# A change to a kernel

A Trainium2 kernel in raw Bass. Each change is traced through the code before it is run; then its result is given, and at the end why.

## The inputs

From the reference program:

~~~python
D_MODEL = 1024
BATCH = 1
SEQ = 1024
DEPTH = 2
GRID_W = 64
CTX_LEN = 256
N_MIXERS = 3
N_MOD = 6
EPS = 1e-6
F32 = jnp.float32
GLA_HEADS = 4
GLA_DK = D_MODEL // 2
GLA_DV = D_MODEL
GLA_HK = GLA_DK // GLA_HEADS
GLA_HV = GLA_DV // GLA_HEADS
GLA_GATE_RANK = 16
GLA_TAU = 16.0
GLA_CHUNK = 64
GLA_IN = 2 * GLA_DK + 2 * GLA_DV
MLA_HEADS = 8
MLA_NOPE = 128
MLA_ROPE = 64
MLA_QK = MLA_NOPE + MLA_ROPE
MLA_V = 128
MLA_Q_RANK = 256
MLA_KV_RANK = 128
MLA_IN = MLA_Q_RANK + MLA_KV_RANK + MLA_ROPE
MLA_QBLOCK = 128
ROPE_THETA = 10000.0
SSM_INNER = 2 * D_MODEL
SSM_HEADDIM = 64
SSM_HEADS = SSM_INNER // SSM_HEADDIM
SSM_STATE = 128
SSM_GROUPS = 4
SSM_CONV = 3
SSM_CHUNK = 64
SSM_BC = SSM_GROUPS * SSM_STATE
SSM_XBC = SSM_INNER + 2 * SSM_BC
SSM_IN = SSM_INNER + SSM_XBC + 2 * SSM_HEADS
FFN_HIDDEN = 2816
FFN_CONV = 3
N_GLA = len(range(0, DEPTH, N_MIXERS))
N_MLA = len(range(1, DEPTH, N_MIXERS))
N_SSM = len(range(2, DEPTH, N_MIXERS))
~~~

The reference program's inputs, by name, type and shape:

~~~text
x: float32 [1, 1024, 1024]
c: float32 [1, 1024]
ctx: float32 [1, 256, 1024]
c_ctx: float32 [1024]
ada_w: float32 [2, 1024, 6144]
ada_b: float32 [2, 6144]
norm_mix_w: float32 [2, 1024]
norm_ffn_w: float32 [2, 1024]
ffn_w_up: float32 [2, 1024, 5632]
ffn_conv_w: float32 [2, 3, 5632]
ffn_conv_b: float32 [2, 5632]
ffn_w_down: float32 [2, 2816, 1024]
gla_w_in: float32 [1, 1024, 3072]
gla_w_g1: float32 [1, 2, 1024, 16]
gla_w_g2: float32 [1, 2, 16, 512]
gla_b_g: float32 [1, 2, 512]
gla_norm_w: float32 [1, 256]
gla_w_out: float32 [1, 1024, 1024]
mla_w_in: float32 [1, 1024, 448]
mla_q_a_norm: float32 [1, 256]
mla_w_uq: float32 [1, 256, 1536]
mla_kv_a_norm: float32 [1, 128]
mla_w_ukv: float32 [1, 128, 2048]
mla_q_norm: float32 [1, 192]
mla_k_norm: float32 [1, 192]
mla_w_out: float32 [1, 1024, 1024]
ssm_w_in: float32 [0, 1024, 5184]
ssm_conv_w: float32 [0, 3, 3072]
ssm_conv_b: float32 [0, 3072]
ssm_dt_bias: float32 [0, 2, 32]
ssm_a_log: float32 [0, 2, 32]
ssm_d: float32 [0, 32]
ssm_norm_w: float32 [0, 2048]
ssm_w_out: float32 [0, 2048, 1024]
~~~

## The kernel

This version passes the check below. Parts that the changes do not touch are left out, as marked.

~~~python
# ... lines 1 to 3 stand in the diff
from concourse import mybir
F32 = mybir.dt.float32
F32R = mybir.dt.float32r
ACT = mybir.ActivationFunctionType
ALU = mybir.AluOpType
AX = mybir.AxisListType
P = 128
D = 1024
KD = D // P
CTX, SEQ = 256, 1024
T = CTX + SEQ
NT = T // P
EPS = 1e-6
BANK = 512
KB = 1024
GH, GDK, GDV = 4, 128, 256
# ... lines 20 to 29 left out
ALL = ((0, 256), (256, 512), (768, 512))
LATENT = ((CTX, 512), (CTX + 512, 512))
BOTH_SEQ = ((0, CTX, 1), (CTX, T, 0))
LATENT_SEQ = ((CTX, T, 0),)
def lead(groups):
    return BANK - groups[0][1]
def split_passes(w_hi, w_lo, x_hi, x_lo):
    return ((w_hi, x_hi), (w_hi, x_lo), (w_lo, x_hi))
class Chip:
    def __init__(self, nc, ctx):
        self.nc, self.ctx, self.n = nc, ctx, 0
        self.stage_sems = []
        self.ps = ctx.enter_context(nc.psum_tensor("ps", [P, 8, BANK], F32))
        self.psf = self.ps[:, :, :].rearrange("p b n -> p (b n)")
        self.total = self.at("squares_total", 218, [P, T])
    def at(self, name, kb, shape, dt=F32):
        self.n += 1
        return self.nc.alloc_sbuf_tensor_at(f"{name}_{self.n}", shape, dt, offset=int(kb * KB))
    def sem(self, name):
        self.n += 1
        self.stage_sems.append(self.nc.alloc_semaphore(name=f"{name}_{self.n}"))
        return self.stage_sems[-1]
    @contextmanager
    def stage(self):
        with self.nc.Block() as block:
            yield block
        self.nc.clear_and_free_semaphores(self.stage_sems)
        self.nc.all_engine_barrier()
# ... lines 58 to 203 stand in the diff
    wide = c.at("wide", kb, [P, 2, T])
    full = c.at("full", kb + 10, [P, 2, T])
    summing = total is None
    if summing:
        total = c.at("total", kb + 20, [P, T])
    rstd = c.at("rstd", kb + 25, [P, T])
    gain = c.at("gain", 20.75, [P, KD, 2])
    gain_set, squared, added, summed, logged, rstd_set, scaled, shifted, hi_set, lo_set = c.sems(
        "gain_set", "squared", "added", "summed", "logged", "rstd_set", "scaled", "shifted",
        "hi_set", "lo_set")
    base = layer * 48 + which * 24
    groups = ALL if first == 0 else LATENT
    pad = lead(groups)
    @block.scalar
    def _(act):
        act.preload_act_table_set("natural_log_exp_and_others")
# ... lines 220 to 227 stand in the diff
        act.activation(rstd[:, span], total[:, span], ACT.Exp, scale=-0.5).then_inc(rstd_set, 1)
        act.wait_ge(gain_set, 1)
        for k in range(KD):
            act.wait_ge(scaled, k + 1)
            if k >= 2:
                act.wait_ge(lo_set, k - 1)
            for a, b, j in seqs:
                act.activation(full[:, k % 2, a:b], wide[:, k % 2, a:b], ACT.Identity,
                               scale=gain[:, k, j:j + 1],
                               bias=c.mod[:, base + k, j:j + 1]).then_inc(shifted, 1)
            act.wait_ge(shifted, len(seqs) * (k + 1))
# ... lines 239 to 248 stand in the diff
            else:
                dve.wait_ge(added, k)
                dve.tensor_tensor(total[:, span], total[:, span], wide[:, k % 2, span],
                                  ALU.add).then_inc(added, 1)
        def scale(k):
            if k >= 2:
                dve.wait_ge(shifted, len(seqs) * (k - 1))
            dve.tensor_tensor(wide[:, k % 2, span], x[:, k, span], rstd[:, span],
                              ALU.mult).then_inc(scaled, 1)
        dve.wait_ge(rstd_set, 1)
        scale(0)
        for k in range(KD):
            if k + 1 < KD:
                scale(k + 1)
            dve.wait_ge(hi_set, k + 1)
            dve.tensor_tensor(h_lo[:, k, span], full[:, k % 2, span],
# ... lines 265 to 270 stand in the diff
            mm = pe.matmul(c.psf[:, pad + t - first:pad + t - first + m], c.ones[:, :], total[:, t:t + m],
                           start=True, stop=True)
# ... lines 273 to 279 stand in the diff
    hi_set, split, done, read, squared, summed = c.sems(
        "w_hi_set", "w_split", "tile_done", "tile_read", "squared", "squares_added")
    copied = [c.sem(f"copied{s}") for s in range(2)]
    span = slice(groups[0][0], T)
    w_in = [c.sem(f"w_in{s}") for s in range(2)]
# ... lines 285 to 290 stand in the diff
                sp.dma_start(raw[:, s, :, :], w_d[i * 2 + s]).then_inc(w_in[s], 16)
        if beside is not None and on == "scalar":
            sp.dma_start(*beside).then_inc(copied[0], 16)
            sp.wait_ge(copied[0], 16)
    @block.gpsimd
    def _(pool):
        pool.sem_inc(split, 2)
        with pool.Fori(0, tiles // 2, 1) as i:
            for s in range(2):
                pool.wait_ge(w_in[s], (i + 1) * 16)
                pool.wait_ge(done, i * 2 + s + 1)
                pool.nop(nofuse=True)
                pool.tensor_scalar(w_hi[:, s, :, :], raw[:, s, :, :], 1.0, 1.0, ALU.mult,
                                   ALU.mult).then_inc(hi_set, 1)
                pool.wait_ge(hi_set, i * 2 + s + 1)
                pool.tensor_tensor(w_lo[:, s, :, :], raw[:, s, :, :],
                                   w_hi[:, s, :, :].bitcast(F32), ALU.subtract).then_inc(split, 1)
    @block.tensor
    def _(pe):
        pe.sem_inc(done, 2)
        def product(s, k, at, t, m):
            for a, b in split_passes(w_hi, w_lo, x_hi, x_lo):
                mm = pe.matmul(c.psf[:, at:at + m], a[:, s, k, :], b[:, k, t:t + m],
                               start=(k == 0 and a is w_hi and b is x_hi), stop=(k == kt - 1 and a is w_lo))
            return mm
        if ready is not None:
            pe.wait_ge(split, 4)
            for k in range(kt):
                pe.wait_ge(ready, k + 1)
                for s in range(2):
                    for t, m in groups:
                        mm = product(s, k, 3 * s * BANK + pad + t - groups[0][0], t, m)
                    if k == kt - 1:
                        mm.then_inc(done, 1)
        if tokens is not None:
            turn, finished, value = tokens
            def share(g, work):
                t, m = groups[g]
                for s, k in work:
                    mm = product(s, k, 3 * s * BANK + pad + t, t, m)
                    if g == len(groups) - 1 and k == kt - 1:
                        mm.then_inc(done, 1)
# ... lines 333 to 335 left out
            pe.wait_ge(split, 4)
# ... lines 337 to 346 left out
        with pe.Fori(0 if ready is None and tokens is None else 1, tiles // 2, 1) as i:
            for s in range(2):
                pe.wait_ge(split, i * 2 + s + 3)
# ... lines 350 to 353 left out
                mm.then_inc(done, 1)
    if beside is not None and on == "vector":
        @block.scalar
        def _(act):
# ... lines 358 to 362 left out
            if squares is not None:
                x, sq, _ = squares
                with act.Fori(0, tiles // 2, 1) as i:
                    for s in range(2):
# ... lines 367 to 369 left out
                        act.activation(sq[:, s, span].unsqueeze(1), x[:, bass.ds(m, 1), span],
                                       ACT.Square).then_inc(squared, 1)
    @engine_of(block, on)
    def _(eng):
        eng.sem_inc(read, 2)
        def tile(i, s):
            eng.wait_ge(done, i * 2 + s + 3)
            if beside is not None and on == "vector":
                eng.wait_ge(copied[s], (i + 1) * 16)
            evacuate(eng, i * 2 + s, c.psf[:, 3 * s * BANK + pad:3 * s * BANK + pad + n]).then_inc(read, 1)
# ... lines 380 to 383 left out
        else:
            _, sq, total = squares
            def add(m, slot):
                eng.wait_ge(squared, m + 1)
                eng.wait_ge(summed, m + 2)
                eng.tensor_tensor(total[:, span], total[:, span], sq[:, slot, span], ALU.add
                                  ).then_inc(summed, 1)
            eng.sem_inc(summed, 1)
            eng.memset(total[:, span], 0.0).then_inc(summed, 1)
# ... lines 393 to 404 left out
def gla_low_rank(c, block, wg1_d, h_hi, h_lo, g1, kb, psum_read):
    nc, pad = c.nc, lead(ALL)
    raw = c.at("wg1", kb, [P, KD, 64])
    w_hi = c.at("wg1_hi", kb + 2, [P, KD, 64], F32R)
    w_lo = c.at("wg1_lo", kb + 4, [P, KD, 64], F32R)
    w_in, hi_set, split, done, ones_set, read = c.sems("wg1_in", "wg1_hi_set", "wg1_split", "g1_done",
                                                       "g1_ones", "g1_read")
    @block.sync
    def _(sp):
        sp.dma_start(raw[:, :, :], wg1_d).then_inc(w_in, 16)
    @block.gpsimd
    def _(pool):
        pool.memset(g1[:, :], 1.0).then_inc(ones_set, 1)
        pool.wait_ge(w_in, 16)
        pool.tensor_scalar(w_hi[:, :, :], raw[:, :, :], 1.0, 1.0, ALU.mult, ALU.mult).then_inc(hi_set, 1)
        pool.wait_ge(hi_set, 1)
        pool.tensor_tensor(w_lo[:, :, :], raw[:, :, :], w_hi[:, :, :].bitcast(F32),
                           ALU.subtract).then_inc(split, 1)
    @block.tensor
    def _(pe):
        pe.wait_ge(split, 1)
        pe.wait_ge(*psum_read)
        for t, m in ALL:
            for k in range(KD):
                for a, b in split_passes(w_hi, w_lo, h_hi, h_lo):
                    mm = pe.matmul(c.psf[0:64, pad + t:pad + t + m], a[:, k, :], b[:, k, t:t + m],
                                   start=(k == 0 and a is w_hi and b is h_hi),
                                   stop=(k == KD - 1 and a is w_lo))
        mm.then_inc(done, 1)
    @block.scalar
    def _(act):
        act.wait_ge(done, 1)
# ... lines 437 to 446 stand in the diff
    hi_set, split, done, read = c.sems("wvr_hi_set", "wvr_split", "vr_done", "vr_read")
# ... lines 448 to 459 stand in the diff
            with pool.Fori(0, tiles // 2, 1) as i:
                for s in range(2):
                    pool.wait_ge(w_in[s], (i + 1) * 16)
                    pool.wait_ge(done, i * (2 * NT) + s * NT + 1)
                    pool.nop(nofuse=True)
                    pool.tensor_scalar(w_hi[:, s, :, :], raw[:, s, :, :], 1.0, 1.0, ALU.mult,
                                       ALU.mult).then_inc(hi_set, 1)
                    pool.wait_ge(hi_set, i * 2 + s + 1)
                    pool.tensor_tensor(w_lo[:, s, :, :], raw[:, s, :, :],
                                       w_hi[:, s, :, :].bitcast(F32), ALU.subtract).then_inc(split, 1)
        @block.tensor
        def _(pe):
            pe.sem_inc(done, NT + 1)
            with pe.Fori(0, tiles // 2, 1) as i:
                for s in range(2):
                    pe.wait_ge(split, i * 2 + s + 3)
                    for t in range(NT):
                        u = s * NT + t
                        pe.wait_ge(read, i * (2 * NT) + u + 1)
                        for k in range(KD):
                            for a, b in split_passes(h_hi, h_lo, w_hi, w_lo):
                                mm = pe.matmul(c.ps[:, u % RING, 0:W], a[:, k, t * P:(t + 1) * P],
                                               b[:, s, k, :], start=(k == 0 and a is h_hi and b is w_hi),
                                               stop=(k == KD - 1 and a is h_lo))
                        mm.then_inc(done, 1)
        @block.scalar
        def _(act):
            act.sem_inc(read, RING)
            for q in range(RING):
                act.sem_inc(stored[q], 16)
            def evacuate(i, function):
                for u in range(2 * NT):
                    q = u % RING
                    act.wait_ge(done, i * (2 * NT) + u + NT + 2)
                    act.wait_ge(stored[q], (i * (2 * NT // RING) + u // RING + 1) * 16)
                    act.activation(out[:, q, :], c.ps[:, q, 0:W], function).then_inc(read, 1)
# ... lines 496 to 502 left out
            for q in range(RING):
                act.wait_ge(stored[q], (2 * NT // RING * (tiles // 2) + 1) * 16)
def gla_scan(c, qk, v, o, g1, tree_d, mask_d, w2_d, vr_d):
# ... lines 506 to 535 left out
    def ends(s):
# ... lines 537 to 547 left out
        def _(sp):
            for dst, src in ((tree_raw[:, :], tree_d), (mask[:, :, :], mask_d), (w2[:, :], w2_d)):
                sp.dma_start(dst, src).then_inc(small, 16)
            sp.dma_start(v[:, :, :], vr_d[:, :, 0:D].rearrange("t p n -> p t n")).then_inc(v_in, 16)
# ... lines 552 to 795 left out
def gla_finish(c, block, o, y_hi, y_lo, gnorm_d, vr_d):
# ... lines 797 to 800 left out
    junk = c.at("squares", 143, [P, GH, GDV])
    r = c.at("r", 147, [P, 2, D])
    y = c.at("y", 155, [P, 2, D])
    small, squared, logged, rs_set, normed, gated, turned, hi_set, lo_set = c.sems(
        "small", "squared", "logged", "rs_set", "normed", "gated", "y_turned", "y_hi_set", "y_lo_set")
    r_in = [c.sem(f"r_in{s}") for s in range(2)]
    def tiles(eng, ahead, behind):
# ... lines 808 to 817 left out
    def _(sp):
        sp.dma_start(gnorm[:, :], gnorm_d.broadcast_to([P, GDV])).then_inc(small, 16)
    @block.scalar
    def _(act):
# ... lines 822 to 837 left out
        def high(i, s):
            t = i * 2 + s
            for half in range(2):
                act.wait_ge(turned, t * 2 + (half + 5))
                act.activation(y_hi[:, 4 * half:4 * half + 4, bass.ds(t * P, P)],
                               c.ps[:, 6 + half, :].rearrange("p (k t) -> p k t", t=P),
                               ACT.Copy).then_inc(hi_set, 1)
        tiles(act, sums, high)
    @block.vector
    def _(dve):
# ... lines 848 to 863 left out
        def low(i, s):
            t = i * 2 + s
            for half in range(2):
                at = slice(4 * half, 4 * half + 4)
                dve.wait_ge(hi_set, t * 2 + (half + 1))
                dve.tensor_tensor(y_lo[:, at, bass.ds(t * P, P)],
                                  c.ps[:, 6 + half, :].rearrange("p (k t) -> p k t", t=P),
                                  y_hi[:, at, bass.ds(t * P, P)].bitcast(F32), ALU.subtract
                                  ).then_inc(lo_set, 1)
        tiles(dve, norm, low)
    def turn(pe, t):
        if t == 0:
            pe.sem_inc(turned, 4)
        pe.wait_ge(gated, t + 3)
        for half in range(2):
            pe.wait_ge(lo_set, t * 2 + (half + 1))
            for k in range(4):
                at = (4 * half + k) * P
                mm = pe.transpose(c.ps[:, 6 + half, k * P:(k + 1) * P], y[:, t % 2, at:at + P], c.ident[:, :])
            mm.then_inc(turned, 1)
    return turn, lo_set, 2
def ffn(c, block, layer, h_hi, h_lo, resid, groups, seqs, wup_d, conv_d, wdn_d, out_d, ready):
    nc = c.nc
    first = groups[0][0]
    n = T - first
    span = slice(first, T)
    pad, G = lead(groups), len(groups)
# ... lines 891 to 908 left out
    cond = {t: j for a, b, j in seqs for t, _ in groups if a <= t < b}
# ... lines 910 to 916 left out
    def tiles(eng, body):
# ... lines 918 to 923 left out
    def _(sp):
        sp.dma_start(cw[:, :], conv_d).then_inc(small, 16)
        with sp.Fori(0, FT, 1) as f:
            for half in range(2):
                sp.wait_ge(up_split, f * 2 + half + 1)
                sp.dma_start(up_raw[:, half, :, :], wup_d[f * 2 + half]).then_inc(up_in[half], 16)
            sp.wait_ge(dn_split, f + 1)
            sp.dma_start(dn_raw[:, :], wdn_d[f]).then_inc(dn_in, 16)
        if out_d is not None:
            for m in range(KD):
                sp.wait_ge(added, (FT - 1) * ND + G * (m + 1) + 2)
                sp.dma_start(out_d[:, m, :], resid[:, m, CTX:T]).then_inc(stored, 16)
            sp.wait_ge(stored, 16 * KD)
# ... lines 937 to 1015 left out
    def _(act):
        act.wait_ge(small, 16)
        def centre(f, half):
            act.wait_ge(up_done, f * 2 + (half + 3))
            act.activation(y[:, half, span], u(half), ACT.Identity,
                           scale=cw[:, bass.ds(f * 8 + (half * 4 + 1), 1)],
                           bias=cw[:, bass.ds(f * 8 + (half * 4 + 3), 1)]).then_inc(centred, 1)
# ... lines 1023 to 1034 left out
    def _(dve):
        dve.sem_inc(u_read, 2)
        dve.sem_inc(added, 2)
        dve.sem_inc(lo_set, 1)
        dve.wait_ge(small, 16)
        C = 2 * len(seqs)
        def convolve(f, half):
# ... lines 1042 to 1048 left out
            for q, (a, b, _) in enumerate(seqs):
                dve.wait_ge(tap, f * (2 * len(seqs)) + (half * len(seqs) + q + 1))
# ... lines 1051 to 1057 left out
        def add(f, j):
            m, (t, w) = j // G, groups[j % G]
            if j == 0:
                dve.wait_ge(added, f * ND + 2)
# ... lines 1062 to 1065 left out
            ).then_inc(added, 1)
        def body(dve, f, s, with_down):
# ... lines 1068 to 1080 left out
            dve.tensor_tensor(y[:, 0, span], y[:, 0, span], y[:, 1, span], ALU.mult).then_inc(mult_set, 1)
            dve.wait_ge(hi_set, f + 1)
            dve.tensor_tensor(act_lo[:, s, span], y[:, 0, span], act_hi[:, s, span].bitcast(F32),
                              ALU.subtract).then_inc(lo_set, 1)
        tiles(dve, body)
        for j in range(ND):
            add(FT - 1, j)
def load_store(c, pairs):
    done = c.sem("copied")
    with c.stage() as block:
        @block.sync
        def _(sp):
            for dst, src in pairs:
                sp.dma_start(dst, src).then_inc(done, 16)
            sp.wait_ge(done, 16 * len(pairs))
def gla_layer(c, a, x0):
    h_hi = c.at("h0_hi", 101, [P, KD, T], F32R)
    h_lo = c.at("h0_lo", 141, [P, KD, T], F32R)
    qk = c.at("qk", 21, [P, 2 * GH, T])
    g1 = c.at("g1", 213, [64, T])
# ... lines 1101 to 1111 stand in the diff
    y_hi = c.at("y_hi", 21, [P, KD, T], F32R)
    y_lo = c.at("y_lo", 61, [P, KD, T], F32R)
    resid = c.at("resid", 141, [P, KD, T])
    with c.stage() as block:
        tokens = gla_finish(c, block, o, y_hi, y_lo, a["gnorm"], a["vr"])
        add_projection(c, block, a["wgo"], y_hi, y_lo, resid, ALL, BOTH_SEQ, 0, 181, (resid[:, :, :], a["xT"]),
                       c.total, tokens=tokens)
    return resid
def add_projection(c, block, w_d, y_hi, y_lo, resid, groups, seqs, layer, kb, load, total, ready=None,
                   tokens=None):
    first = groups[0][0]
    added = c.sem("resid_added")
    sq = c.at("resid_sq", kb + 3 * KD, [P, 2, T])
    def evacuate(dve, m, ps):
        for a, b, j in seqs:
            r = resid[:, bass.ds(m, 1), a:b]
# ... lines 1128 to 1130 left out
            if b < T:
                last.then_inc(added, 1)
        return last
    project(c, block, w_d, KD, KD, y_hi, y_lo, groups, kb, evacuate, on="vector", beside=load,
            squares=(resid, sq, total), ready=ready, tokens=tokens)
def ffn_layer(c, a, layer, resid, first, out_d=None):
    groups, seqs = (ALL, BOTH_SEQ) if first == 0 else (LATENT, LATENT_SEQ)
    h_hi = c.at("hf_hi", 21, [P, KD, T], F32R)
    h_lo = c.at("hf_lo", 61, [P, KD, T], F32R)
    with c.stage() as block:
        ready = normalise(c, block, layer, 1, resid, h_hi, h_lo, 101, first, seqs, c.total)
# ... lines 1142 to 1144 left out
def mla_latents(c, a, raw, cq_hi, cq_lo, ckv, ckv_hi, ckv_lo, k_pe, pe_sq, rope, norms, half):
    nc = c.nc
    sq = c.at("sq", 21, [P, 4, T])
    total = c.at("total", 41, [P, 2, T])
    rstd = c.at("rstd", 51, [P, 2, T])
    full = c.at("full", 61, [P, 2, T])
    turn = c.at("turn", 71, [P, T])
# ... lines 1152 to 1154 left out
    small, squared, summed, logged, rstd_set, full_set, hi_set, lo_set, rotated, folded, copied = c.sems(
# ... lines 1156 to 1159 left out
    with c.stage() as block:
        @block.sync
        def _(sp):
            for dst, src in ((qa[:, :], a["qa"]), (kva[:, :], a["kva"]), (norms[:, 0:2], a["qn"]),
                             (norms[:, 2:4], a["kn"]), (half[:, :], a["eye"][2]), (fold[:, :], a["eye"][3]),
                             (rope[:, :], a["rope"])):
                sp.dma_start(dst, src).then_inc(small, 16)
        @block.scalar
        def _(act):
            for j in range(4):
                act.activation(sq[:, j, :], raw[:, j, :], ACT.Square).then_inc(squared, 1)
            for n, (at, width) in enumerate(((A, Q_RANK), (B, P))):
                act.wait_ge(summed, n + 1)
                act.activation(total[:, n, :], c.psf[:, at:at + T], ACT.Ln, scale=1.0 / width,
                               bias=c.eps[:, :]).then_inc(logged, 1)
            for n in range(2):
                act.wait_ge(logged, n + 1)
                act.activation(rstd[:, n, :], total[:, n, :], ACT.Exp, scale=-0.5).then_inc(rstd_set, 1)
            act.wait_ge(summed, 3)
            act.activation(pe_sq[:, :], c.psf[:, A:A + T], ACT.Copy).then_inc(copied, 1)
            act.wait_ge(folded, 1)
            act.activation(k_pe[:, :], c.psf[:, B:B + T], ACT.Copy).then_inc(copied, 1)
# ... lines 1182 to 1220 left out
        def _(pool):
            for j in range(3):
                pool.wait_ge(full_set, j + 1)
                dst, src = (cq_hi[:, j, :], full[:, j, lat]) if j < 2 else (ckv_hi[:, :], ckv[:, :])
                pool.tensor_scalar(dst, src, 1.0, 1.0, ALU.mult, ALU.mult).then_inc(hi_set, 1)
# ... lines 1226 to 1233 left out
def attention(c, a, cq_hi, cq_lo, ckv, ckv_hi, ckv_lo, k_pe, pe_sq, rope, norms, o2):
# ... lines 1235 to 1249 left out
    sq = c.at("k_sq", 176, [P, T])
# ... lines 1251 to 1267 left out
    (s_done, max_set, neg_set, p_set, inv_set, normed, turned, pth_set, ptl_set, pv_done, o_set) = c.sems(
        "s_done", "max_set", "neg_set", "p_set", "inv_set", "normed", "turned", "pth_set", "ptl_set",
        "pv_done", "o_set")
# ... lines 1271 to 1289 left out
        def _(sp):
            sp.dma_start(wkv[:, :], a["wukv"][0]).then_inc(wkv_in, 16)
            sp.dma_start(wq[:, :, :], a["wuq"][0]).then_inc(wq_in, 16)
            with sp.Fori(0, MH - 1, 1) as h:
                sp.wait_ge(piece_done, h * NP + NP)
                sp.wait_ge(w_split, h * 2 + 2)
                sp.dma_start(wkv[:, :], a["wukv"][h + 1]).then_inc(wkv_in, 16)
                sp.dma_start(wq[:, :, :], a["wuq"][h + 1]).then_inc(wq_in, 16)
# ... lines 1298 to 1619 left out
def mla_layer(c, a, resid):
    h_hi = c.at("h1_hi", 21, [P, KD, T], F32R)
    h_lo = c.at("h1_lo", 61, [P, KD, T], F32R)
    raw = c.at("latents", 101, [P, 4, T])
    def keep(act, m, ps):
        return act.activation(raw[:, bass.ds(m, 1), :], ps.unsqueeze(1), ACT.Copy)
    with c.stage() as block:
        ready = normalise(c, block, 1, 0, resid, h_hi, h_lo, 101, 0, BOTH_SEQ)
# ... lines 1628 to 1644 left out
    with c.stage() as block:
        ready = split_outputs(c, block, o2, y_hi, y_lo)
        add_projection(c, block, a["wmo"], y_hi, y_lo, resid, LATENT, LATENT_SEQ, 1, 181,
                       (resid[:, :, CTX:T], a["spill"]), c.total, ready)
def split_outputs(c, block, o2, y_hi, y_lo):
    hi_set, lo_set = c.sems("y_hi_set", "y_lo_set")
    @block.scalar
    def _(act):
        for k in range(MH):
            act.activation(y_hi[:, k, CTX:T], o2[:, k, :], ACT.Copy).then_inc(hi_set, 1)
    @block.vector
    def _(dve):
        for k in range(MH):
            dve.wait_ge(hi_set, k + 1)
            dve.tensor_tensor(y_lo[:, k, CTX:T], o2[:, k, :], y_hi[:, k, CTX:T].bitcast(F32), ALU.subtract
                              ).then_inc(lo_set, 1)
    return lo_set
def build(nc, a, out):
# ... lines 1663 to 1669 stand in the diff
        ffn_layer(c, a, 1, resid, CTX, out)
def tree_constants():
    t = np.arange(P)
    tree = np.zeros((2, P, NBLK, P), np.float32)
    mask = np.zeros((2, P, CUM, P), np.float32)
    for level in range(LEVELS):
        size = P >> level
        middle = t // size * size + size // 2 - 1
        low, high = np.minimum(t, middle), np.maximum(t, middle)
        tree[0, :, level, :] = (t[:, None] > low) & (t[:, None] <= high)
        mask[0, :, level, :] = ((t[:, None] // size == t[None] // size)
                                & (t[:, None] <= middle[:, None]) & (t[None] > middle[None]))
    mask[0, :, DIAG, :] = np.eye(P)
# ... lines 1683 to 1688 left out
def rope_table():
    n = ROPE // 4
    inv = np.float32(10000.0) ** (-np.arange(n, dtype=np.float32) / np.float32(n))
    at = np.arange(SEQ)
    ang = np.concatenate([(at // 64)[:, None].astype(np.float32) * inv,
                          (at % 64)[:, None].astype(np.float32) * inv], axis=1)
    cos, sin = np.cos(ang).T, np.sin(ang).T
    table = np.zeros((P, T), np.float32)
    table[:ROPE, :CTX] = 1.0
    table[:ROPE, CTX:] = np.concatenate([cos, cos])
    table[ROPE:, CTX:] = np.concatenate([-sin, sin])
    return table
def tiles_of(w, width):
    k, m = w.shape
    return np.ascontiguousarray(w.reshape(k // P, P, m // width, width).transpose(2, 1, 0, 3))
def columns(v):
    return np.ascontiguousarray(v.reshape(-1, P).T)
def swapped(a):
    h = a.shape[-1] // 2
    return np.concatenate([a, a[..., h:], a[..., :h]], axis=-1)
def lay_out(i):
    i = {k: np.asarray(v) for k, v in i.items()}
# ... lines 1711 to 1718 stand in the diff
    half = np.zeros((P, P), np.float32)
    half[:ROPE] = 1.0
    fold = np.tile(np.eye(ROPE, dtype=np.float32), (2, 2))
    a["eye"] = np.stack([np.ones((P, P), np.float32), np.eye(P, dtype=np.float32), half, fold])
    w = i["gla_w_in"][0]
    dk = GH * GDK
    a["wqk"] = tiles_of(w[:, :2 * dk], P)
    a["wvr"] = tiles_of(w[:, 2 * dk:], 256)
    g1 = np.zeros((D, 64), np.float32)
    w2 = np.zeros((64, dk), np.float32)
    for d in range(2):
        g1[:, 32 * d:32 * d + RANK] = i["gla_w_g1"][0, d]
        w2[32 * d:32 * d + RANK] = i["gla_w_g2"][0, d]
        w2[32 * d + RANK] = i["gla_b_g"][0, d]
    a["wg1"] = tiles_of(g1, 64)[0]
# ... lines 1734 to 1758 left out
def kernel(**inputs):
# ... lines 1760 to 1763 left out
    drams = {k: nc.dram_tensor(f"in_{k}", v.shape, F32, kind="ExternalInput").ap()
             for k, v in arrays.items()}
    drams["vr"] = nc.dram_tensor("vr", (NT, P, 2 * D), F32).ap()
    drams["spill"] = nc.dram_tensor("spill", (P, KD, SEQ), F32).ap()
# ... lines 1768 to 1772 left out
~~~

## The check

Each version is built for the chip and then run in the instruction-level simulator with its race detector on. The run must end, and the outputs must be finite and agree with the reference within bounds. A version can fail by a data race, a semaphore race, a deadlock, NaN or inf, wrong values, a read of memory that it has not written, or a refusal by the build. The simulator fills memory that was never written with NaN and refuses most reads of bytes that still belong to an earlier tile. The race detector takes semaphore waits and drains, with what follows from them, as order. Queue order serves between TensorE's matmuls and transposes, except in the row-tile case below; on another engine it does not order a compute instruction's write after an earlier compute instruction's read, whatever the distance. It also counts as data races, when nothing orders them, two engines on one PSUM bank and 32-partition quadrant, reads included; two matmuls from different row tiles of one tiling mode into one bank and quadrant; and two Pool instructions in which different Q7 cores both read or both write the same 16 partitions, the cores being counted from each operand's start partition. A wait on an engine's compute instruction covers its earlier compute instructions. Most reads of SBUF or PSUM bytes last written under another tensor's name are refused, padding included.

## Change 1, to the kernel above

~~~diff
--- before.py
+++ after.py
@@ -1,3 +1,4 @@
+import itertools
 from contextlib import ExitStack, contextmanager
 import numpy as np
 import concourse.bass as bass
@@ -58,146 +59,87 @@
         self.stage_sems = []
     def sems(self, *names):
         return [self.sem(n) for n in names]
-def modulation(c, cT_d, adaw_d, adab_d, normw_d, ones_d, x, x_d, total):
-    nc, N, R = c.nc, 24, 3
-    c.mod = c.at("mod", 17, [P, 96, 2])
-    c.normw = c.at("normw", 17.75, [P, 4, KD])
-    c.ones = c.at("ones", 18, [P, P])
-    c.ident = c.at("ident", 18.5, [P, P])
-    c.eps = c.at("eps", 19, [P, 1])
-    c.q_scale = c.at("q_scale", 20.5, [P, 2 * GH])
-    bias = c.at("adab", 61, [P, 96])
-    cond = c.at("cond", 62, [P, KD, 2])
-    act_cond = c.at("act_cond", 63, [P, KD, 2])
-    row = c.at("row", 64, [2, R, BANK])
-    cond_hi = c.at("cond_hi", 63.25, [P, KD, 2], F32R)
-    cond_lo = c.at("cond_lo", 63.5, [P, KD, 2], F32R)
-    w = c.at("adaw", 70, [P, R, KD, BANK])
-    w_hi = c.at("adaw_hi", 118, [P, R, KD, BANK], F32R)
-    w_lo = c.at("adaw_lo", 166, [P, R, KD, BANK], F32R)
-    small, cond_ready, rows, row_copied, turned, mod_ready, eps_set = c.sems(
-        "small", "cond_ready", "rows", "row_copied", "turned", "mod_ready", "eps_set")
-    w_in = [c.sem(f"adaw_in{s}") for s in range(R)]
-    sq = c.at("x_sq", 214, [P, BANK])
-    x_in, squared, summed, cond_set, w_hi_set, w_split = c.sems(
-        "x_in", "squared", "squares_added", "cond_set", "adaw_hi_set", "adaw_split")
-    HALF = KD // 2
-    with c.stage() as block:
+class Modulation:
+    FIRST, REST0 = 16, 32
+    def __init__(self, c, adaw_d):
+        self.c, self.adaw_d = c, adaw_d
+        c.mod = c.at("mod", 17, [P, 96, 2])
+        c.normw = c.at("normw", 17.75, [P, 4, KD])
+        c.ones = c.at("ones", 18, [P, P])
+        c.ident = c.at("ident", 18.5, [P, P])
+        c.eps = c.at("eps", 19, [P, 1])
+        c.q_scale = c.at("q_scale", 20.5, [P, 2 * GH])
+        self.cond = c.at("cond", 91, [P, 2, D])
+        self.bias = c.at("adab", 99, [P, 96])
+    def dot(self, dve, w, n, j, junk):
+        return dve.tensor_tensor_reduce(junk, w, self.cond[:, j, :], 1.0, self.bias[:, n:n + 1],
+                                        ALU.mult, ALU.add, self.c.mod[:, n, j:j + 1])
+    def first(self, block, x, x_d, cond_d, adab_d, normw_d, ones_d):
+        c = self.c
+        raw = c.at("adaw_first", 101, [P, self.FIRST, D])
+        junk = c.at("adaw_product", 211, [P, 2, D])
+        bias_in, cond_in, consts_in, cond_set, mod_set, eps_set = c.sems(
+            "adab_in", "cond_in", "consts_in", "cond_set", "mod_set", "eps_set")
+        x_in = [c.sem(f"x_in{k}") for k in range(KD)]
+        w_in = [c.sem(f"adaw_in{n}") for n in range(self.FIRST)]
         @block.sync
         def _(sp):
-            for dst, src in ((cond[:, :, :], cT_d), (bias[:, :], adab_d), (c.normw[:, :, :], normw_d),
-                             (c.ones[:, :], ones_d[0]), (c.ident[:, :], ones_d[1])):
-                sp.dma_start(dst, src).then_inc(small, 16)
-            with sp.Fori(0, N // R, 1) as i:
-                for s in range(R):
-                    sp.wait_ge(w_split, i * (2 * R) + 2 * s + 2)
-                    sp.dma_start(w[:, s, :, :], adaw_d[i * R + s]).then_inc(w_in[s], 16)
+            sp.dma_start(self.cond[:, :, :], cond_d.broadcast_to([P, 2, D])).then_inc(cond_in, 16)
+            sp.dma_start(self.bias[:, :], adab_d).then_inc(bias_in, 16)
+            for n in range(self.FIRST):
+                sp.dma_start(raw[:, n, :], self.adaw_d[n]).then_inc(w_in[n], 16)
         @block.scalar
         def _(act):
-            act.wait_ge(small, 80)
-            act.activation(act_cond[:, :, :], cond[:, :, :], ACT.Silu).then_inc(cond_ready, 1)
-            act.wait_ge(cond_ready, 1)
-            act.activation(cond_hi[:, :, :], act_cond[:, :, :], ACT.Copy).then_inc(cond_set, 1)
-            def high(i, s):
-                act.wait_ge(w_in[s], (i + 1) * 16)
-                act.wait_ge(rows, i * R + s + 1)
-                for k in (0, HALF):
-                    act.activation(w_hi[:, s, k:k + HALF, :], w[:, s, k:k + HALF, :], ACT.Copy
-                                   ).then_inc(w_hi_set, 1)
-            def copy(i, s):
-                act.wait_ge(rows, i * R + s + R + 1)
-                act.activation(row[:, s, :], c.ps[0:2, s, :], ACT.Copy).then_inc(row_copied, 1)
-            for s in range(R):
-                high(0, s)
-                if s:
-                    copy(0, s - 1)
-                else:
-                    act.dma_start(x[:, :, :], x_d).then_inc(x_in, 16)
-            with act.Fori(1, N // R, 1) as i:
-                for s in range(R):
-                    high(i, s)
-                    copy(i - 1, R - 1) if s == 0 else copy(i, s - 1)
-            copy(N // R - 1, R - 1)
-        @block.gpsimd
-        def _(pool):
-            pool.memset(total[:, :], 0.0).then_inc(summed, 1)
-            pool.wait_ge(x_in, 16)
-            n = 0
             for k in range(KD):
-                for t, m in ALL:
-                    pool.wait_ge(summed, n + 1)
-                    pool.tensor_tensor(sq[:, 0:m], x[:, k, t:t + m], x[:, k, t:t + m], ALU.mult
-                                       ).then_inc(squared, 1)
-                    pool.wait_ge(squared, n + 1)
-                    pool.tensor_tensor(total[:, t:t + m], total[:, t:t + m], sq[:, 0:m], ALU.add
-                                       ).then_inc(summed, 1)
-                    n += 1
-        @block.tensor
-        def _(pe):
-            pe.sem_inc(rows, R)
-            pe.wait_ge(cond_set, 2)
-            def product(i, s):
-                pe.wait_ge(mod_ready, i * R + s + 1)
-                for k in range(KD):
-                    if k % HALF == 0:
-                        pe.wait_ge(w_split, i * (2 * R) + (2 * s + 1 + k // HALF + 2 * R))
-                    for a, b in split_passes(cond_hi, cond_lo, w_hi, w_lo):
-                        mm = pe.matmul(c.ps[0:2, s, :], a[:, k, :], b[:, s, k, :],
-                                       start=(k == 0 and a is cond_hi and b is w_hi),
-                                       stop=(k == KD - 1 and a is cond_lo))
-                mm.then_inc(rows, 1)
-            def turn(i, s):
-                pe.wait_ge(row_copied, i * R + s + 1)
-                pe.nop(nofuse=True)
-                for j in range(4):
-                    mm = pe.transpose(c.ps[:, 3 + s, 2 * j:2 * j + 2],
-                                      row[:, s, j * P:(j + 1) * P], c.ident[0:2, 0:2])
-                mm.then_inc(turned, 1)
-            for s in range(R):
-                product(0, s)
-                if s:
-                    turn(0, s - 1)
-            with pe.Fori(1, N // R, 1) as i:
-                for s in range(R):
-                    product(i, s)
-                    turn(i - 1, R - 1) if s == 0 else turn(i, s - 1)
-            turn(N // R - 1, R - 1)
+                act.dma_start(x[:, k, :], x_d[:, k, :]).then_inc(x_in[k], 16)
+                if k == 0:
+                    for dst, src in ((c.ones[:, :], ones_d[0]), (c.normw[:, :, :], normw_d),
+                                     (c.ident[:, :], ones_d[1])):
+                        act.dma_start(dst, src).then_inc(consts_in, 16)
+            act.wait_ge(cond_in, 16)
+            act.activation(self.cond[:, :, :], self.cond[:, :, :], ACT.Silu).then_inc(cond_set, 1)
         @block.vector
         def _(dve):
             dve.memset(c.eps[:, :], EPS).then_inc(eps_set, 1)
             dve.memset(c.q_scale[:, 0:GH], GDK ** -0.5).then_inc(eps_set, 1)
             dve.memset(c.q_scale[:, GH:2 * GH], 1.0).then_inc(eps_set, 1)
-            dve.sem_inc(mod_ready, R)
-            dve.sem_inc(w_split, 2 * R)
-            dve.wait_ge(small, 80)
+            dve.wait_ge(bias_in, 16)
             dve.wait_ge(cond_set, 1)
-            dve.tensor_tensor(cond_lo[:, :, :], act_cond[:, :, :], cond_hi[:, :, :].bitcast(F32),
-                              ALU.subtract).then_inc(cond_set, 1)
-            def low(i, s):
-                for k in (0, HALF):
-                    dve.wait_ge(w_hi_set, i * (2 * R) + (2 * s + 1 + k // HALF))
-                    dve.tensor_tensor(w_lo[:, s, k:k + HALF, :], w[:, s, k:k + HALF, :],
-                                      w_hi[:, s, k:k + HALF, :].bitcast(F32), ALU.subtract
-                                      ).then_inc(w_split, 1)
-            def add_bias(i, s):
-                n = i * R + s
-                dve.wait_ge(turned, i * R + s + 1)
-                dve.tensor_tensor(
-                    c.mod[:, bass.ds(n * 4, 4), :],
-                    c.ps[:, 3 + s, 0:8].rearrange("p (j c) -> p j c", c=2),
-                    bias[:, bass.ds(n * 4, 4)].unsqueeze(2).broadcast_to([P, 4, 2]),
-                    ALU.add).then_inc(mod_ready, 1)
-            for s in range(R):
-                low(0, s)
-                if s == 2:
-                    add_bias(0, 0)
-            with dve.Fori(1, N // R, 1) as i:
-                for s in range(R):
-                    low(i, s)
-                    add_bias(i, s - 2) if s >= 2 else add_bias(i - 1, s + R - 2)
-            add_bias(N // R - 1, 1)
-            add_bias(N // R - 1, 2)
-def normalise(c, block, layer, which, x, h_hi, h_lo, kb, first, seqs, total=None):
+            for n in range(self.FIRST):
+                dve.wait_ge(w_in[n], 16)
+                for j in range(2):
+                    if n:
+                        dve.wait_ge(mod_set, 2 * n + j - 1)
+                    self.dot(dve, raw[:, n, :], n, j, junk[:, j, :]).then_inc(mod_set, 1)
+            dve.wait_ge(mod_set, 2 * self.FIRST)
+            dve.wait_ge(consts_in, 48)
+        return x_in, consts_in, eps_set
+    def later(self, block, blocks, conds, slots, kb, junk, tiles, opened=None):
+        c = self.c
+        raw = c.at("adaw_ring", kb, [P, slots, D])
+        w_in = [c.sem(f"adaw_ring{s}") for s in range(slots)]
+        mod_set = c.sem("mod_set")
+        ends = list(itertools.accumulate(len(conds(n)) for n in blocks))
+        def load(sp, tile):
+            if tile == 0 and opened is not None:
+                sp.wait_ge(*opened)
+            for i in range(tile * len(blocks) // tiles, (tile + 1) * len(blocks) // tiles):
+                if i >= slots:
+                    sp.wait_ge(mod_set, ends[i - slots])
+                sp.dma_start(raw[:, i % slots, :], self.adaw_d[blocks[i]]).then_inc(w_in[i % slots], 16)
+        @block.vector
+        def _(dve):
+            done = 0
+            for i, n in enumerate(blocks):
+                dve.wait_ge(w_in[i % slots], 16 * (i // slots + 1))
+                for j in conds(n):
+                    if done:
+                        dve.wait_ge(mod_set, done)
+                    self.dot(dve, raw[:, i % slots, :], n, j, junk).then_inc(mod_set, 1)
+                    done += 1
+        return load
+def normalise(c, block, layer, which, x, h_hi, h_lo, kb, first, seqs, total=None, x_in=None, consts_in=None,
+              eps_set=None):
     nc = c.nc
     n = T - first
     span = slice(first, T)
@@ -220,8 +162,14 @@
         for k in range(KD if summing else 0):
             if k >= 2:
                 act.wait_ge(added, k - 1)
+            if x_in is not None:
+                act.wait_ge(x_in[k], 16)
             act.activation(wide[:, k % 2, span], x[:, k, span], ACT.Square).then_inc(squared, 1)
-        act.wait_ge(summed, 1)
+        if x_in is None:
+            act.wait_ge(summed, 1)
+        else:
+            act.wait_ge(added, KD)
+            act.wait_ge(eps_set, 3)
         act.activation(total[:, span], c.psf[:, pad:pad + n], ACT.Ln, scale=1.0 / D,
                        bias=c.eps[:, :]).then_inc(logged, 1)
         act.wait_ge(logged, 1)
@@ -239,10 +187,11 @@
             act.activation(h_hi[:, k, span], full[:, k % 2, span], ACT.Copy).then_inc(hi_set, 1)
     @block.vector
     def _(dve):
-        dve.scalar_tensor_tensor(gain[:, :, :], c.mod[:, base + 8:base + 16, :], 1.0,
-                                 c.normw[:, 2 * layer + which, :].unsqueeze(2).broadcast_to([P, KD, 2]),
+        nj = len(seqs)
+        dve.scalar_tensor_tensor(gain[:, :, 0:nj], c.mod[:, base + 8:base + 16, 0:nj], 1.0,
+                                 c.normw[:, 2 * layer + which, :].unsqueeze(2).broadcast_to([P, KD, nj]),
                                  ALU.add, ALU.mult).then_inc(gain_set, 1)
-        for k in range(KD if summing else 0):
+        for k in range(KD if summing and x_in is None else 0):
             dve.wait_ge(squared, k + 1)
             if k == 0:
                 dve.tensor_copy(total[:, span], wide[:, 0, span]).then_inc(added, 1)
@@ -265,6 +214,15 @@
                               h_hi[:, k, span].bitcast(F32), ALU.subtract).then_inc(lo_set, 1)
     @block.tensor
     def _(pe):
+        if x_in is not None:
+            pe.wait_ge(consts_in, 48)
+            for k in range(KD):
+                pe.wait_ge(squared, k + 1)
+                for t, m in groups:
+                    mm = pe.matmul(c.psf[:, pad + t - first:pad + t - first + m], c.ones[:, :],
+                                   wide[:, k % 2, t:t + m], start=(k == 0), stop=(k == KD - 1))
+                mm.then_inc(added, 1)
+            return
         if summing:
             pe.wait_ge(added, KD)
         for t, m in groups:
@@ -273,7 +231,7 @@
         mm.then_inc(summed, 1)
     return lo_set
 def project(c, block, w_d, tiles, kt, x_hi, x_lo, groups, kb, evacuate, on="scalar", beside=None,
-            squares=None, ready=None, tokens=None):
+            squares=None, ready=None, tokens=None, load_more=None):
     raw = c.at("w_raw", kb, [P, 2, kt, P])
     w_hi = c.at("w_hi", kb + kt, [P, 2, kt, P], F32R)
     w_lo = c.at("w_lo", kb + 2 * kt, [P, 2, kt, P], F32R)
@@ -285,6 +243,12 @@
     n, pad = sum(m for _, m in groups), lead(groups)
     @block.sync
     def _(sp):
+        if load_more is not None:
+            for m in range(tiles):
+                sp.wait_ge(split, m + 1)
+                sp.dma_start(raw[:, m % 2, :, :], w_d[m]).then_inc(w_in[m % 2], 16)
+                load_more(sp, m)
+            return
         with sp.Fori(0, tiles // 2, 1) as i:
             for s in range(2):
                 sp.wait_ge(split, i * 2 + s + 1)
@@ -437,10 +401,10 @@
         act.wait_ge(ones_set, 1)
         for q in (0, 32):
             act.activation(g1[q:q + RANK, :], c.psf[q:q + RANK, pad:pad + T], ACT.Copy).then_inc(read, 1)
-def gla_values(c, wvr_d, vr_d, h_hi, h_lo):
+def gla_values(c, wvr_d, vr_d, h_hi, h_lo, modulate):
     nc, W, RING = c.nc, 256, 5
     tiles = 2 * D // W
-    raw = c.at("wvr_raw", 85, [P, 2, KD, W])
+    raw = c.at("wvr_raw", 61, [P, 2, KD, W])
     w_hi = c.at("wvr_hi", 181, [P, 2, KD, W], F32R)
     w_lo = c.at("wvr_lo", 197, [P, 2, KD, W], F32R)
     out = c.at("vr_out", 218, [P, RING, W])
@@ -448,12 +412,14 @@
     w_in = [c.sem(f"wvr_in{s}") for s in range(2)]
     stored = [c.sem(f"vr_stored{q}") for q in range(RING)]
     with c.stage() as block:
+        load_more = modulate.later(block, range(48, 96), lambda n: (0, 1) if n < 64 else (0,), 3, 77,
+                                   c.psf[:, 6 * BANK:8 * BANK], tiles)
         @block.sync
         def _(sp):
-            with sp.Fori(0, tiles // 2, 1) as i:
-                for s in range(2):
-                    sp.wait_ge(split, i * 2 + s + 1)
-                    sp.dma_start(raw[:, s, :, :], wvr_d[i * 2 + s]).then_inc(w_in[s], 16)
+            for m in range(tiles):
+                sp.wait_ge(split, m + 1)
+                sp.dma_start(raw[:, m % 2, :, :], wvr_d[m]).then_inc(w_in[m % 2], 16)
+                load_more(sp, m)
         @block.gpsimd
         def _(pool):
             pool.sem_inc(split, 2)
@@ -1101,11 +1067,16 @@
     def keep(act, m, ps):
         return act.activation(qk[:, bass.ds(m, 1), :], ps.unsqueeze(1), ACT.Copy,
                               scale=c.q_scale[:, bass.ds(m, 1)])
+    modulate = Modulation(c, a["adaw"])
     with c.stage() as block:
-        ready = normalise(c, block, 0, 0, x0, h_hi, h_lo, 181, 0, BOTH_SEQ, c.total)
-        psum_read = project(c, block, a["wqk"], 2 * GH, KD, h_hi, h_lo, ALL, 61, keep, ready=ready)
+        x_in, consts_in, eps_set = modulate.first(block, x0, a["xT"], a["cond"], a["adab"], a["normw"], a["eye"])
+        ready = normalise(c, block, 0, 0, x0, h_hi, h_lo, 181, 0, BOTH_SEQ, None, x_in, consts_in, eps_set)
+        load_more = modulate.later(block, range(16, 48), lambda n: (0, 1), 4, 181,
+                                   c.psf[:, 6 * BANK:8 * BANK], 2 * GH, (ready, KD))
+        psum_read = project(c, block, a["wqk"], 2 * GH, KD, h_hi, h_lo, ALL, 61, keep, ready=ready,
+                            load_more=load_more)
         gla_low_rank(c, block, a["wg1"], h_hi, h_lo, g1, 85, psum_read)
-    gla_values(c, a["wvr"], a["vr"], h_hi, h_lo)
+    gla_values(c, a["wvr"], a["vr"], h_hi, h_lo, modulate)
     v = c.at("v", 61, [P, NT, D])
     o = c.at("o", 101, [P, NT, D])
     gla_scan(c, qk, v, o, g1, a["tree"], a["mask"], a["w2"], a["vr"])
@@ -1663,7 +1634,6 @@
     with ExitStack() as ctx:
         c = Chip(nc, ctx)
         x0 = c.at("x0", 21, [P, KD, T])
-        modulation(c, a["cT"], a["adaw"], a["adab"], a["normw"], a["eye"], x0, a["xT"], c.total)
         resid = gla_layer(c, a, x0)
         ffn_layer(c, a, 0, resid, 0)
         mla_layer(c, a, resid)
@@ -1711,8 +1681,8 @@
     tokens = np.concatenate([i["ctx"][0], i["x"][0]])
     a = {}
     a["xT"] = np.ascontiguousarray(tokens.reshape(T, KD, P).transpose(2, 1, 0))
-    a["cT"] = np.ascontiguousarray(np.stack([i["c"][0], i["c_ctx"]]).reshape(2, KD, P).transpose(2, 1, 0))
-    a["adaw"] = np.concatenate([tiles_of(i["ada_w"][n], BANK) for n in range(2)])
+    a["cond"] = np.ascontiguousarray(np.stack([i["c"][0], i["c_ctx"]])[None])
+    a["adaw"] = np.ascontiguousarray(np.concatenate([i["ada_w"][n].T for n in range(2)]).reshape(96, P, D))
     a["adab"] = columns(i["ada_b"].reshape(-1))
     norms = np.stack([i["norm_mix_w"][0], i["norm_ffn_w"][0], i["norm_mix_w"][1], i["norm_ffn_w"][1]])
     a["normw"] = np.ascontiguousarray(norms.reshape(4, KD, P).transpose(2, 0, 1))
~~~

### Trace

1. Hunks in order.
 - `itertools` is imported.
 - `modulation` (matmul form, own stage, also filling `total`) is removed. `Modulation` replaces it with `cond` at 91, `adab` at 99, `adaw_first` at 101, `adaw_product` at 211 and a ring `adaw_ring`, using DVE dot products.
 - `normalise` gains `x_in`, `consts_in`, `eps_set`. Squares are summed on PE into banks 0-2, and `added` is incremented by PE. `gain` is sliced to `nj`.
 - `project` gains `load_more`, with an unrolled SP loop.
 - `gla_values` moves `wvr_raw` from 85 to 61 and loads blocks 48-95.
 - `gla_layer` wires it up; `build` drops the call; `lay_out` replaces `cT` by `cond` and re-lays `adaw`.

2. Space in the first stage, in KB.
 - x0 21-61, project 61-85, low rank 85-91, cond 91-99 (2*1024*4 bytes), adab 99-99.375.
 - adaw_first is 16*4 = 64, so 101-165, over h_hi (101-141) and h_lo (141-181).
 - wide 181-191, full 191-201, total 201-206, rstd 206-211.
 - adaw_product 211-219, over g1 (213-218) and the first KB of squares_total.
 - The ring of 4 slots is 181-197, over wide and full.
 So four overlaps need an order.

3. Does an `h_hi` write meet a read of adaw_first? DVE runs `dve.wait_ge(mod_set, 2 * self.FIRST)`, that is 32, all dots complete, and only then the `gain` instruction. ACT waits for `gain_set` 1 before any Identity, and `h_hi` follows that. Every load into adaw_first was waited for by a dot. `h_lo` is written by DVE after the same wait. Ordered.

4. Does `pool.memset(g1[:, :], 1.0)` run early over adaw_product? Pool first finishes project's loop, whose last trip (i=3, s=1) waits for `done` 8. Two of those come from `pe.sem_inc(done, 2)`, so six tiles were multiplied, and PE took those after `ready` 8, which DVE produced after `mod_set` 32. The memset is behind the dots. The squares_total KB is next written by a memset in `add_projection`, before its reads, in a later stage.

5. Does the ring overwrite wide or full too soon? Tile 0 does `sp.wait_ge(*opened)`, `lo_set` 8. The eighth `lo_set` follows `hi_set` 8, which follows all `shifted` and `scaled`; PE's reads of wide ended before ACT passed `added` 8. All readers are covered.

6. Can that wait deadlock? SP issues weight tile 0, then blocks on `lo_set` 8 before weight tile 1. PE's project code needs `split` 4, hence tile 1. But `lo_set` comes from DVE and ACT, which need only PE's squares code, placed before project in the PE stream. That needs x, consts and `squared`. DVE reaches normalise once the `first` loads arrive, issued earlier on SP. So `lo_set` reaches 8, SP goes on, and only time is lost.

7. Ring trips, first stage: 32 blocks, 4 per tile, `ends` = 2, 4, ... 64.
 - Tile 0: i=0..3, no reuse wait.
 - Tile 1, i=4: waits `mod_set` 2, both dots of i=0; DVE expects 32 on slot 0.
 - Tile 7, i=31: waits ends[27]=56; DVE waits 16*8=128 on slot 3.
 Each slot has one DMA in flight. DVE `later` waits only on loads and its own dots. SP's `split` 8 at m=7 depends on Pool, PE and ACT evacuation, none of which wait on DVE by then. There is no cycle.

8. In `gla_values`: 48 blocks, 6 per tile, 3 slots. `ends` reaches 32 after 16 blocks, then steps by one to 64. i=3 waits 2; i=47 waits ends[44]=61, where ends[15]=32 plus 29 gives 61. Space: wvr_raw 61-77, ring 77-89, cond 91-99 and adab still intact, wvr_hi 181-197, wvr_lo 197-213. wg1 and project buffers there are dead after the stage. Nothing collides.

9. Is the junk in PSUM safe? `c.psf[:, 6 * BANK:8 * BANK]` is banks 6 and 7. Project's largest column is 3*512+256+1280 = 3072 = 6*512, so banks 0-5; low rank uses banks 0-2; the value ring uses 0-4. The Trainium skill's PSUM page allows VectorE 4-byte writes to PSUM, and the junk is F32. It also wants one PSUM tensor input at most; here there is none. The dots write the same junk in turn, but each waits `mod_set, done`.

10. First-stage junk has two halves: at n, j the wait is 2n+j-1. At n=1, j=0 that is 1, the dot (0,0); at n=15, j=1 it is 30, dot (14,1). Write after write is ordered.

11. PE squares. `squared` k+1 precedes three matmuls, `start=(k == 0)`, into columns 256-511, 512-1023 and 1024-1535: one bank each. The skill's `first_mm` rule is per bank, so no group clears another. ACT's square k waits `added` k-1, so matmuls 0..k-2 have ended before wide[k%2] is rewritten: k=2 waits 1, k=7 waits 6. Ln waits `added` 8, incremented on the last matmul. DVE's loop, the other incrementer of `added`, is skipped for this case. Project's writes to those banks wait on `ready`, after Ln.

12. First writes before reads.
 - `c.eps` and `q_scale`: DVE memsets, ACT waits `eps_set` 3.
 - `ones`, `normw`, `ident`: 48, waited by PE and DVE.
 - `cond`: DMA, `cond_in`, Silu in place, `cond_set`.
 - `bias`: `bias_in`.
 - x in DVE `scale`: `rstd_set` follows ACT's eight `x_in` waits.
 - `total` is first written by Ln, since it is now a local buffer.
 The Silu call precedes the table preload, and Square and the rest follow it.

13. Values. `ada_w[n].T` stacked is 12288 by 1024; as (96, P, D), row p of block n is column n*128+p. `columns` gives the bias the same index. Index 0 is c and 1 is c_ctx, as `seqs` expects. Blocks 0-47 get both; 48-63 get both for layer 1's BOTH_SEQ norm (shift 48-55, scale 56-63). Blocks 64-95 get only j=0, used with LATENT sequences. The `gain` slice with nj=1 then avoids unwritten j=1 entries, and `gain[:, k, 0]` is the one read. The residual lines that read the gate are left out; they loop over `seqs`, which holds only j=0.

14. Is `tensor_tensor_reduce` legal? Operands are two SBUF tensors at partition 0, an immediate, a [P,1] scalar and a [P,1] accumulator output. The Trainium skill allows a [P,1] scalar per partition; it does not give this call's argument order, which reads naturally as scale, initial value, two ops, accumulator.

15. Unwaited final `mod_set` increments end the block before the clear. Consumers of those mod columns are in later stages, past Block exit and `all_engine_barrier`. The removed code ended the same way with `mod_ready`, and nothing here reads earlier.

16. Weighing: no fault was met. The riskiest access is the ring over wide and full, closed by `sp.wait_ge(*opened)` at `lo_set` 8; next is adaw_first under h_hi, closed by `mod_set` 32 before `gain_set`. The remaining doubt is the reduce call's form. The forecast is a pass.

Verdict before the run: it passes the check (chance of passing: 83 in 100).

### Result

The version passed the check. It also gave the right result on a Trainium2 chip.

## Why change 1 passed

A near version failed with a data race:

~~~text
RaceCondition: Single-core race (core 0)
WRITE(adaw_product_16_65) without proper synchronization with prior op WRITE(adaw_product_16_65) which is DVE instruction #4, but this WRITE is only synchronized with DVE instructions through #0.
[cut]
~~~

From that version to this one:

~~~diff
--- before.py
+++ after.py
@@ -78,5 +78,5 @@
         c = self.c
         raw = c.at("adaw_first", 101, [P, self.FIRST, D])
-        junk = c.at("adaw_product", 211, [P, D])
+        junk = c.at("adaw_product", 211, [P, 2, D])
         bias_in, cond_in, consts_in, cond_set, mod_set, eps_set = c.sems(
             "adab_in", "cond_in", "consts_in", "cond_set", "mod_set", "eps_set")
@@ -109,5 +109,7 @@
                 dve.wait_ge(w_in[n], 16)
                 for j in range(2):
-                    self.dot(dve, raw[:, n, :], n, j, junk[:, :]).then_inc(mod_set, 1)
+                    if n:
+                        dve.wait_ge(mod_set, 2 * n + j - 1)
+                    self.dot(dve, raw[:, n, :], n, j, junk[:, j, :]).then_inc(mod_set, 1)
             dve.wait_ge(mod_set, 2 * self.FIRST)
             dve.wait_ge(consts_in, 48)
@@ -128,8 +130,12 @@
         @block.vector
         def _(dve):
+            done = 0
             for i, n in enumerate(blocks):
                 dve.wait_ge(w_in[i % slots], 16 * (i // slots + 1))
                 for j in conds(n):
+                    if done:
+                        dve.wait_ge(mod_set, done)
                     self.dot(dve, raw[:, i % slots, :], n, j, junk).then_inc(mod_set, 1)
+                    done += 1
         return load
 def normalise(c, block, layer, which, x, h_hi, h_lo, kb, first, seqs, total=None, x_in=None, consts_in=None,
~~~

Each dot product writes its full product to a scratch buffer that nobody reads, as well as the sum into `c.mod`. The scratch is reused, so two dots on the vector engine write the same bytes, and the check does not take queue order there as order. In `first`, the near version gave every dot `junk[:, :]` of one `[P, D]` buffer, and no dot waited on `mod_set` for an earlier one. Its message names a write to `adaw_product` against an earlier write to `adaw_product` by DVE instruction #4, with order known only through #0. Three memsets come first in that engine's block, so #4 is likely the dot n=0, j=0 or a close neighbour; the message does not name the second instruction.

Here `junk` is `[P, 2, D]`, one half per j, and from n=1 on `dve.wait_ge(mod_set, 2 * n + j - 1)` stands before each dot. Dot (n, j) has index 2n+j, and the wait covers indices up to 2n+j-2, which is the last writer of the same half. In `later`, with one junk region, `dve.wait_ge(mod_set, done)` waits for every earlier dot. The rule comes from the check and the message; the vector engine page likewise says its pipeline flush is no data-visibility fence.

The trace in hindsight. The forecast was right. Step 10 decided it for `first`: wait 1 at n=1, j=0 and 30 at n=15, j=1, both recounted as right; step 9 did it for `later` with `mod_set, done`.

Step 2 miscounts in "four overlaps": its own list names six overlaid tensors, `h_hi`, `h_lo`, `g1`, `squares_total`, `wide` and `full`. Steps 3 to 5 treat all six.

Step 4 is false in saying that the `squares_total` KB is next written by a memset in `add_projection`. `vr_out` stands at 218 too, and the ACT write to `out[:, 0, :]` in `gla_values` covers that KB first. That is also in a later stage, past the barrier, so the conclusion holds.

Step 15 rests on the block's exit, whose builder code is not printed. Step 13's gate lines are left out and it says so. The pass settles step 14's doubt about the call form for the build, and the chip run gave the right result.

To carry over. When vector-engine instructions write a shared scratch output that nobody reads, check that each write waits for the last write to the same bytes or has a drain between them, and for a wait, count that the value reaches that instruction's own increment or a later compute instruction's.
